# A change to a kernel

A Trainium2 kernel in raw Bass. Each change is traced through the code before it is run; then its result is given, and at the end why.

## The inputs

From the reference program:

~~~python
D_MODEL = 1024
BATCH = 1
SEQ = 256
DEPTH = 2
HEAD_DIM = 64
N_HEADS = 4
BRANCH_WIDTH = N_HEADS * HEAD_DIM
N_BRANCHES = 4
Q_BLOCK = 128
RMS_EPS = 1e-6
DSW_PATTERNS = ((128, 1), (512, 4), (2048, 16))
MLA_Q_RANK = 192
MLA_KV_RANK = 128
MLA_NOPE_DIM = 64
MLA_ROPE_DIM = 32
MLA_V_DIM = 64
ROPE_THETA = 10000.0
NSA_CMP_BLOCK = 32
NSA_CMP_STRIDE = 16
NSA_CMP_HIDDEN = 128
NSA_SEL_BLOCK = 64
NSA_TOP_N = 16
NSA_WINDOW = 512
NSA_KV_DIM = 64
NSA_FORCE_SCORE = 1e9
N_ALIBI_HEADS = 8
D_IN = sum(w for _, w in IN_SPLITS)
N_MIXERS = 2
N_ATTN_LAYERS = (DEPTH + 1) // 2
N_RWKV_LAYERS = DEPTH // 2
DA_HEADS = 8
DA_HEAD_DIM = D_MODEL // (2 * DA_HEADS)
DA_QBLOCK = 128
RMS_EPS_2 = 1e-5
RW_HEAD = 64
RW_HEADS = D_MODEL // RW_HEAD
RW_DECAY_LORA = max(32, int(round(1.8 * D_MODEL ** 0.5 / 32)) * 32)
RW_AAA_LORA = max(32, int(round(1.8 * D_MODEL ** 0.5 / 32)) * 32)
RW_MV_LORA = max(32, int(round(1.3 * D_MODEL ** 0.5 / 32)) * 32)
RW_GN_EPS = 64e-5
MOE_GROUPS = 4
def setup_inputs(seed=0):
    out = dict(first_inputs(seed))
    for name, value in second_inputs(seed + 1).items():
        if name != "x":
            out[name + "_2"] = value
    return out
def setup_inputs(seed=0):
    import zlib
    import numpy as np
    out = dict(_drawn_inputs(seed))
    spreads = {}
    factors = {'mla_q_norm': 7.563,
     'mla_kv_norm': 4.418,
     'nsa_b1': 8.0,
     'nsa_b2': 6.786,
     'b_merge': 8.0,
     'attn_subln_g_2': 6.259,
     'rw_w1_2': 8.0,
     'rw_w2_2': 8.0,
     'rw_a0_2': 5.66,
     'rw_k_k_2': 8.0,
     'rw_k_a_2': 7.034,
     'rw_lnx_g_2': 22.492,
     'rw_lnx_b_2': 24.318,
     'moe_rg_b_2': 8.0,
     'moe_re_b_2': 8.0}
    for name, (base, spread) in spreads.items():
        noise = np.random.default_rng([zlib.crc32(name.encode()), seed]).standard_normal(out[name].shape)
        drawn = base * np.exp(spread * noise) if base else spread * noise
        out[name] = __import__('jax').numpy.asarray(drawn.astype(out[name].dtype))
    for name, factor in factors.items():
        out[name] = (out[name] * factor).astype(out[name].dtype)
    return out
~~~

## The kernel

This version passes the check below. Parts that the changes do not touch are left out, as marked.

~~~python
import math
from contextlib import ExitStack
import numpy as np
import concourse.bass as bass
from concourse import mybir
F = mybir.dt.float32
ALU = mybir.AluOpType
ACT = mybir.ActivationFunctionType
AX = mybir.AxisListType.X
ADD, SUB, MUL, MAX, MIN = ALU.add, ALU.subtract, ALU.mult, ALU.max, ALU.min
P = 128
S = 256
D = 1024
NT = 2
KT = 8
# ... lines 16 to 26 left out
HORD = (0, 2, 1, 3)
# ... lines 28 to 39 left out
        for tt in range(NT):
            w = P * (tt + 1)
            out[f"{name}{tt}"] = full[:, tt * P:(tt + 1) * P, :w].transpose(1, 0, 2).reshape(P, 4 * w)
    per_tile("ba", np.stack([np.where(cnt > 0, lc - sl_a[h] * dist, NEG) for h in HORD]))
    per_tile("bc", np.stack([np.where(dist >= 0, -sl_c[h] * dist, NEG) for h in HORD]))
    per_tile("cz", np.stack([causal] * 4))
# ... lines 46 to 50 left out
    for tt in range(NT):
# ... lines 52 to 83 left out
class Done:
    def __init__(self, sem):
        self.sem, self.n, self.at, self.known = sem, 0, {}, False
# ... lines 87 to 97 left out
    def name(self, name):
        assert not self.known or self.at[name] == self.n, (name, self.at[name], self.n)
        self.at[name] = self.n
    def __call__(self, name):
        return self.sem, self.at[name] if self.known else 1
# ... lines 103 to 142 left out
class Chunks:
    def __init__(self, sems):
        self.sems, self.at = sems, {}
    def landed(self, name):
        k, _, count = self.at.get(name, (0, None, 16))
        return self.sems[k], count
# ... lines 149 to 152 left out
def bc(ap, shape):
    return ap.to_broadcast(shape)
def flat(a):
    return a.rearrange("p k s -> p (k s)")
def two(p, w):
    return p.rearrange("p (a n) -> p a n", a=2)[:, :, 0:w]
# ... lines 159 to 164 left out
def wcols(ap, kt, w):
    return ap[:, 0:kt * w].rearrange("p (k n) -> p k n", k=kt)
# ... lines 167 to 173 left out
def memory(nc, T, out, ctx):
# ... lines 175 to 180 left out
    m.T, m.out = T, out
    m.dve, m.act, m.pool, m.pe = Done(sem("dve_done")), Done(sem("act_done")), Done(sem("pool_done")), Done(sem("pe_done"))
    m.engines = (m.dve, m.act, m.pool, m.pe)
    m.ps = Slots([ctx.enter_context(nc.psum_tensor(f"ps{i}", [P, 1024], F))[:, :] for i in range(4)])
# ... lines 185 to 195 left out
    m.hT = sb("hT", 2 * D).rearrange("p (k s) -> p k s", k=KT)
# ... lines 197 to 199 left out
    at = [0]
    def carve(w):
        a = arena[:, at[0]:at[0] + w]
        at[0] += w
        assert at[0] <= 21868, at[0]
        return a
    tab = m.tab = {}
# ... lines 207 to 210 left out
        tab[k] = m.tcom[:, o:o + tabs[k].shape[1]]
# ... lines 212 to 214 left out
    m.idn = tab["idn"]
# ... lines 216 to 222 left out
    def rrow(name, w, off=0):
        return m.row[:, RO[name] + off:RO[name] + off + w]
# ... lines 225 to 232 left out
    m.vcol, m.rrow, m.sml, m.VO = vcol, rrow, sml, VO
    for k in FIRST_TABLES:
        tab[k] = carve(tabs[k].shape[1])
    m.w_uq = [carve(2 * 384).rearrange("p (k n) -> p k n", k=2) for _ in range(L1)]
    m.w_ukv = [carve(512) for _ in range(L1)]
# ... lines 238 to 246 stand in the diff
    f.tmp = carve(1024)
    f.qTc = carve(512).rearrange("p (j s) -> p j s", j=2)
    b0 = at[0]
    carve(2048)
    z0 = at[0]
    f.zb = [carve(1024), carve(512)]
    f.sgates = [a.rearrange("p a b -> p (a b)") for a in (m.mT, m.hb, m.lnr)] + [arena[:, b0:b0 + 2048]]
    at[0] = z0
    f.cq = carve(704).rearrange("p (t n) -> p t n", t=NT)
    f.cT = carve(768).rearrange("p (k s) -> p k s", k=3)
    at[0] = z0
    f.blk, f.kcv = carve(1024).rearrange("p (q a n) -> p q a n", q=32, a=2), carve(256)
    at[0] = b0
# ... lines 260 to 262 left out
    at[0] = b0
# ... lines 264 to 271 stand in the diff
    d.oT = carve(2048).rearrange("p (k s) -> p k s", k=KT)
    d.o = carve(2048).rearrange("p (t n) -> p t n", t=NT)
    d.tmp, d.lneg, d.sub = carve(256), carve(1), carve(1)
    at[0] = OWN
    d.qT, d.kT = (carve(2048).rearrange("p (h s) -> p h s", h=8) for _ in range(2))
    d.v = carve(2048).rearrange("p (t n) -> p t n", t=NT)
    d.Sb, d.Pb, d.PTb = ([carve(512), carve(1024)] for _ in range(3))
    d.S2, d.P2 = ([carve(512), carve(1024)] for _ in range(2))
    at[0] = 0
    e = m.moe = Memory()
    e.acc = m.mT.rearrange("p k s -> p (k s)").rearrange("p (t d) -> p t d", t=NT)
# ... lines 283 to 302 left out
    at[0] = OWN
    e.lent = [carve(SLOT) for _ in range(MORE)]
    at[0] = scratch
# ... lines 306 to 310 left out
    at[0] = 0
# ... lines 312 to 322 left out
    at[0] = OWN
# ... lines 324 to 334 left out
    r.S = [None, r.st.rearrange("p k n -> p (k n)"), tab["cz1"][:, 0:512], tab["cz1"][:, 512:1024]]
    return m
def tensor_program(t, m):
    pe, act, dve, pool = m.pe, m.act, m.dve, m.pool
    tab, idn, hT, x = m.tab, m.idn, m.hT, m.x
    ps = m.ps
    ps.restart()
    def mm(lst, name=None):
        for n, (o, l, r, first, last) in enumerate(lst):
            i = t.matmul(o, l, r, start=first, stop=last, skip_group_check=True)
            if n == len(lst) - 1:
                i.then_inc(*pe.one(name))
# ... lines 347 to 354 left out
    def tr(lst, name=None):
        for n, (o, a, e) in enumerate(lst):
            i = t.transpose(o, a, e)
            if n == len(lst) - 1:
                i.then_inc(*pe.one(name))
    def tile(name, *free):
        p, old = ps.take(name, *free)
        for engine, done in old:
            t.wait_ge(*engine(done))
        return p
    def proj_T(w, rhs, nk, outs):
        return [(o, w[:, k, c], rhs[:, k, :], k == 0, k == nk - 1) for o, c in outs for k in range(nk)]
    def proj_tok(lhs, w, nk, o, c):
        return [(o[i], lhs[:, k, i * P:(i + 1) * P], w[:, k, c], k == 0, k == nk - 1) for i in range(NT) for k in range(nk)]
# ... lines 369 to 374 stand in the diff
                p = tile(f"{T} score{i}", (dve, f"{T} sc{i}"))
                for engine, done in ready:
                    t.wait_ge(*engine(done))
                mm(score(p, i), f"{T} score{i}")
        def turned():
# ... lines 380 to 394 stand in the diff
        p = tile(n, (act, n + " out a"), (dve, n + " out b"))
        t.wait_ge(*dve(n + " scaled"))
        tr([(p[:, k * P:(k + 1) * P], m.hb[:, i, k * P:(k + 1) * P], idn) for k in range(KT)], n)
    def first_layer(l):
        f, L = m.first, f"l{l} "
# ... lines 400 to 403 left out
        def tok_major(name, wn, w, kw, c0, *free):
            p = tile(L + name, *free)
            o = p.rearrange("p (t n) -> p t n", t=NT)
            t.wait_ge(*m.w.landed(L + wn))
            mm(proj_tok(hT, wcols(m.w(L + wn), KT, kw), KT, [o[:, i, 0:w] for i in range(NT)], slice(c0, c0 + w)), L + name)
        def heads_T(name, wn, kw, c0, n, *free):
            p = tile(L + name, *free)
            t.wait_ge(*m.w.landed(L + wn))
            mm(proj_T(wcols(m.w(L + wn), KT, kw), hT, KT,
                      [(p[:, i * 256:(i + 1) * 256], slice(c0 + i * P, c0 + (i + 1) * P)) for i in range(2 * n)]), L + name)
        def fill(n=2):
            for _ in range(n):
                g = len(gates)
                gates.append(g)
                wn, name = L + f"merge{g // 2}", L + f"gate{g}"
# ... lines 419 to 424 left out
                if g % 2 == 0:
                    p = tile(name, (act, name + " p1"), (dve, name + " out"))
                    t.wait_ge(*m.w.landed(wn))
# ... lines 428 to 434 left out
                else:
# ... lines 436 to 438 left out
                    t.wait_ge(*pool(L + f"gate{g - 1} s4"))
                    part(3, s2, b22, 3)
        def score_qk(q, k):
            def go(p, i):
                SL = P * (i + 1)
# ... lines 444 to 454 stand in the diff
            for half in range(2):
# ... lines 456 to 462 stand in the diff
            return lambda h, s: q[:, s, h * 64:(h + 1) * 64]
        if l == 0:
# ... lines 465 to 484 stand in the diff
        if l == 0:
            t.wait_ge(m.first_landed, m.n_first)
        scores, turned, values = attn(L + "a", score_qk(qT, lambda hh, j: kT[64 * hh:64 * hh + 64, j]), place(v),
# ... lines 488 to 498 stand in the diff
            for k, (o_, w) in enumerate(((0, 128), (128, 64), (192, 128))) for i in range(NT)], L + "b cT")
# ... lines 500 to 518 left out
        def score_b(p, i):
            SL, tk = P * (i + 1), slice(i * P, (i + 1) * P)
# ... lines 521 to 523 left out
        wv = wcols(m.w(L + "in4"), KT, 396)
        p = tile(L + "c k", (act, L + "c kw"))
        t.wait_ge(*m.w.landed(L + "in4"))
        lst = [(p[:, 512 * n:512 * n + 256], wv[:, k, P * n:P * n + P], hT[:, k, :], k == 0, k == 7) for n in range(2) for k in range(KT)]
# ... lines 528 to 540 left out
        t.wait_ge(*m.w.landed(L + "nsa1"))
# ... lines 542 to 544 left out
        values_b()
# ... lines 546 to 552 stand in the diff
        values()
        p = tile(L + "c kc", (dve, L + "c vc"))
        t.wait_ge(*dve(L + "c hid"))
        lst = [(p[64 * hh:64 * hh + 64, 0:32], m.w2n[l][:, 0, :], f.hid[:, 0, :], True, True) for hh in range(2)]
# ... lines 557 to 559 left out
        for i in (1, 0):
            tk = slice(i * P, (i + 1) * P)
            p = tile(L + f"n score{i}", (dve, L + f"n sc{i}"))
            t.wait_ge(*dve(L + "c vc"))
            mm([(p[:, hh * 512 + j * 32:hh * 512 + j * 32 + 32], f.qTc[64 * hh:64 * hh + 64, j, tk],
                 f.kcd[64 * hh:64 * hh + 64, :], True, True) for j in range(2) for hh in range(2)], L + f"n score{i}")
# ... lines 566 to 580 stand in the diff
        values()
        for s in range(2):
            w = S - s * P
            p = tile(L + f"d z{s}", (dve, L + f"d z{s}"))
# ... lines 585 to 594 stand in the diff
        sp, lst = f.sp, []
        for u in range(4):
            o = p[:, u * 256:(u + 1) * 256]
            lst.append((o, tab["upp"], sp[0][:, u * 256:(u + 1) * 256], True, False))
# ... lines 599 to 603 left out
# ... lines 604 to 619 stand in the diff
        merge(3)
        for i in range(NT):
            p = tile(L + f"out{i}", (dve, L + f"x{i}"))
            ws = [wcols(m.w(L + f"wout{half}"), KT, 512) for half in range(2)]
            for half in range(2):
                t.wait_ge(*m.w.landed(L + f"wout{half}"))
# ... lines 626 to 639 left out
    def product(n, srcT, i, ks, *ready, halves=range(2)):
        name = f"{n} out{i}"
        if ks[0] == 0 and halves[0] == 0:
            tile(name, (dve, f"{n} ln{i}"))
            ps.held.add(ps.of[name])
            for half in range(2):
                t.wait_ge(*m.w.landed(f"{n} wo{half}"))
# ... lines 647 to 663 left out
    def diff_attention():
        d = m.diff
        units = [(g, i) for g in range(4) for i in (1, 0)]
        def opened(n, first, last, *free):
            if first:
                tile(n, *free)
                ps.held.add(ps.of[n])
                t.wait_ge(*m.w.landed(n))
# ... lines 672 to 679 left out
        def proj_v(half, i, ks=range(KT)):
# ... lines 681 to 687 left out
        def score(g, i):
            SL, n = P * (i + 1), f"da{g}{i} score"
# ... lines 690 to 697 left out
            p = tile(n + "tr", (act, n + "pt"))
            t.wait_ge(*dve(n + "a"))
            tr([(p[:, c * P:(c + 1) * P], a[:, c * P:(c + 1) * P], idn) for c in range(2 * (i + 1))], n + "tr")
        def values(g, i):
            n = f"da{g}{i} "
            p = tile(n + "pv", (act, n + "o"))
            t.wait_ge(*act(n + "pt"))
# ... lines 705 to 711 left out
        def oT(i, half):
            name = f"da oT{i}{half}"
            p = tile(name, (act, name + " out a"), (dve, name + " out b"))
            t.wait_ge(*dve(f"da o{i}{half} normed"))
# ... lines 716 to 770 left out
    def moe(l):
# ... lines 772 to 782 left out
        pg, pt = psum[2], psum[3]
# ... lines 784 to 794 left out
        def first_round(pr, q):
            gv = wcols(m.w(M + f"{pr} gu{q}"), 2, 2 * D)
            xp = e.xe[pr // 2 % 2].rearrange("p (k e n) -> p k e n", k=KT, e=4)
            t.wait_ge(*m.w.landed(M + f"{pr} gu{q}"))
# ... lines 799 to 811 left out
        def several(pr, before, R):
# ... lines 813 to 840 left out
            dst = (psum[0][:, 512:1024], psum[1][:, 0:512], psum[1][:, 512:1024])
# ... lines 842 to 859 left out
            for q in range(2):
                t.wait_ge(*m.w.landed(wd[q]))
# ... lines 862 to 1001 left out
        ps.free = [((dve, M + "end"), (act, M + "experts"))] * 4
# ... lines 1003 to 1009 left out
    def rwkv():
        r = m.rw
        B = blocks(m)
# ... lines 1013 to 1033 left out
        lv = wcols(m.w("rw lora1"), KT, 288)
# ... lines 1035 to 1040 left out
        mm([o for k in range(KT) for o in ((p[0:64, 0:256], lv[:, k, 0:64], r.xb[:, k, :], k == 0, k == 7),
                                           (p[64:128, 512:768], lv[:, k, 64:128], r.xc[:, k, :], k == 0, k == 7))], "rw wa")
# ... lines 1043 to 1058 left out
        lst = [(p[:, 0:256], lv[:, k, 128:256], r.xb[:, k, :], k == 0, k == 7) for k in range(KT)]
# ... lines 1060 to 1099 left out
        def summed(left, n, step):
            for i in range(NT):
                if step > 1:
                    t.wait_ge(*dve(f"rw{i} {n}{step - 1} out"))
                quads(i, f"{n}{step}", B[i][left], B[i]["X" if step > 1 else "Y"], dve)
# ... lines 1105 to 1127 left out
        for i in range(NT):
            t.wait_ge(*act(f"rw{i} sq d out"))
# ... lines 1130 to 1198 left out
        def scan(c):
            name = f"rw scan{c}"
            p = tile(name, (dve, f"rw S{c + 1}"))
            t.wait_ge(*dve(f"rw S{c}"))
# ... lines 1203 to 1205 left out
        def seen(i, chunks):
# ... lines 1207 to 1209 left out
            for c in chunks:
                t.wait_ge(*dve(f"rw S{2 * i + c}"))
            mm([(blk_of(p, c, 8 * a + k), r.rT[64 * a:64 * a + 64, k, i * P + 64 * c:i * P + 64 * c + 64],
                 blk_of(r.S[2 * i + c], a, k), True, True) for k in range(KT) for c in chunks for a in range(2)], name)
        def oT(i, half):
            name = f"rw oT{i}{half}"
            p = tile(name, (act, name + " out"))
            t.wait_ge(*dve(f"rw o{i}{half} normed"))
# ... lines 1218 to 1259 left out
def vector_program(v, m):
    pe, act, dve, pool = m.pe, m.act, m.dve, m.pool
    tab, x, ps, sml, vcol, rrow = m.tab, m.x, m.ps, m.sml, m.vcol, m.rrow
# ... lines 1263 to 1265 left out
    def tt(o, a, b, op, name=None):
        after_own()
        v.tensor_tensor(o, a, b, op).then_inc(*dve.one(name))
# ... lines 1269 to 1283 left out
    def cp(o, a, name=None):
        after_own()
        v.tensor_copy(o, a).then_inc(*dve.one(name))
# ... lines 1287 to 1298 left out
    def norm_in(l, i):
        n = f"norm{l}{i}"
        ss = sml(n, 1)
        if l:
            v.wait_ge(*pe(f"l0 out{i}"))
# ... lines 1304 to 1306 left out
        v.wait_ge(*act(n + " sq"))
# ... lines 1308 to 1325 left out
    def sums(n, T, guard):
        sm = sml(f"{T} sm{n}", 4)
        v.wait_ge(*act(f"{T} exp{n}"))
        if guard:
# ... lines 1330 to 1355 stand in the diff
        def merge(b):
            for half in range(2):
                n = L + f"merge{b}{half}"
                sg = f.sgates[b][:, 1024 * half:1024 * half + 1024]
                v.wait_ge(*pe(n))
                v.wait_ge(*act(L + f"gate{4 * b + 2 * half + 1} out"))
                tt(sg, sg, ps(n), MUL, n + " out")
# ... lines 1363 to 1370 stand in the diff
                g = len(gates)
                gates.append(g)
                name, p = L + f"gate{g}", ps(L + f"gate{g}")
# ... lines 1374 to 1388 left out
            norm_in(l, i)
        v.wait_ge(*pe(L + "a v"))
        cp(f.v, two(ps(L + "a v"), 512)[:, :, 0:256], L + "a v")
        v.wait_ge(*act(L + "a gate sigmoid"))
        tt(gate, two(ps(L + "a v"), 512)[:, :, 256:512], tmp[:, 0:512].rearrange("p (t n) -> p t n", t=NT), MUL, L + "a gate")
        cq, cT, qk, rp = f.cq, f.cT, f.qk, f.rp
        v.wait_ge(*pe(L + "b c"))
# ... lines 1396 to 1409 stand in the diff
        ts(ss[:, 2:4], ss[:, 2:4], 1.0 / 128, 1e-6, MUL, ADD, L + "b ms")
        v.wait_ge(*act(L + "b rms"))
        rec(ss, ss)
        for i in range(NT):
            ts(cq[:, i, 0:192], cq[:, i, 0:192], ss[:, i:i + 1], None, MUL, None)
            ts(cq[:, i, 192:320], cq[:, i, 192:320], ss[:, 2 + i:3 + i], None, MUL, None, L + "b cq normed" if i else None)
        gate_of("b gate")
        p = ps(L + "b cT")
        v.wait_ge(*pe(L + "b cT"))
        ts(cT[:, 0, :], p[:, 0:256], vcol("qn", 2 * l), None, MUL, None)
        ts(cT[0:64, 1, :], p[0:64, 256:512], vcol("qn", 2 * l + 1, slice(0, 64)), None, MUL, None)
        ts(cT[:, 2, :], p[:, 512:768], vcol("kvn", l), None, MUL, None, L + "b cT")
        for i in range(NT):
            cp(qk[:, 8 + 4 * i:12 + 4 * i, :], bc(cq[:, i, 320:352].unsqueeze(1), [P, 4, 32]))
# ... lines 1424 to 1437 left out
        ms(tmp[:, 0:512], 0.0)
        p = ps(L + "b rT")
        v.wait_ge(*pe(L + "b rT"))
        cp(f.rT, p[:, 0:256])
# ... lines 1442 to 1448 stand in the diff
        v.wait_ge(*pe(L + "c v"))
# ... lines 1450 to 1452 left out
        v.wait_ge(*act(L + "c kw"))
        for q in range(2):
            for a in range(2):
                h = slice(64 * a, 64 * a + 64)
                tt(f.blk[h, 16 * q:16 * q + 16, a, 0:15], f.kcv[h, 16 * q:16 * q + 240].rearrange("p (n q) -> p q n", q=16),
# ... lines 1458 to 1470 stand in the diff
        h15 = hid[:, :, 0:15]
# ... lines 1472 to 1478 left out
        ts(cg, cg, 1.0, None, ADD, None)
        rec(cg, cg)
        v.wait_ge(*act(L + "c gelu"))
# ... lines 1482 to 1494 stand in the diff
        ts(f.kcd, p[:, 0:32], vcol("nb2", l), None, ADD, None)
# ... lines 1496 to 1518 stand in the diff
        zb, sp, lg = f.zb, f.sp, f.lg
        for s in range(2):
            w = S - s * P
# ... lines 1522 to 1529 stand in the diff
            stt(sp[s], zb[s], 0.0, lg[s], MAX, ADD)
            tt(zb[s], zb[s], sp[s], SUB)
# ... lines 1532 to 1538 stand in the diff
        tt(zb[0], zb[0], ps(L + "d sum0"), SUB, L + "d s0")
        v.wait_ge(*pe(L + "d sum1"))
        tt(zb[1], zb[1], ps(L + "d sum1")[:, 0:512], SUB, L + "d s1")
        fill()
        v.wait_ge(*act(L + "d exp"))
        for s in range(2):
            w = S - s * P
            l4 = lg[s].rearrange("p (u n) -> p u n", u=4)
# ... lines 1547 to 1554 stand in the diff
        fill(4)
        merge(3)
    def final_norm(i):
        n = f"fn{i}"
        ss = sml(n, 1)
        v.wait_ge(*pe(f"l1 out{i}"))
        tt(x[:, i, :], x[:, i, :], ps(f"l1 out{i}"), ADD, f"l1 x{i}")
        v.wait_ge(*act(n + " sq"))
# ... lines 1563 to 1590 left out
    def diff_attention():
# ... lines 1592 to 1603 left out
        def front(g, i):
            n = f"da{g}{i}"
            if g > 1:
                v.wait_ge(*pe(f"da{g - 2}{i} tr"))
            scores("", n, ps(f"da{g}{i} score"), (d.Sb, d.S2)[g % 2][i], P * (i + 1), 0.125, tab[f"cz{i}"], False)
        def back(g, i):
            n, SL = f"da{g}{i}", P * (i + 1)
            Sb, Pb = (d.Sb, d.S2)[g % 2][i], (d.Pb, d.P2)[g % 2][i]
            ri = sums("", n, False)
# ... lines 1613 to 1618 left out
        def squares(i, half):
            o4, h4, ss = heads(i, half, d.o), heads(i, half, m.hb), sml(f"da o{i}{half}", 4)
# ... lines 1621 to 1624 left out
        def normed(i, half):
            o4, ss = heads(i, half, d.o), sml(f"da o{i}{half}", 4)
            v.wait_ge(*act(f"da o{i}{half} rms"))
            rec(ss, ss)
            tt(o4, o4, bc(ss.unsqueeze(2), [P, 4, 128]), MUL, f"da o{i}{half} normed")
# ... lines 1630 to 1683 left out
    def gates_of(l):
# ... lines 1685 to 1688 left out
        v.wait_ge(*act(M + "gates exp"))
# ... lines 1690 to 1698 left out
    def moe(l):
        e, M = m.moe, f"moe{l} "
        acc, pos, gates, psum = e.acc, e.pos, e.gates, ps.tiles
        ts(pos, e.sel, -1000.0, 1000.0, MUL, ADD)
        gate_in(l)
        pg, pt = psum[2], psum[3]
# ... lines 1705 to 1719 left out
        def next_four(pr, buf, way):
            if pr // 2 + 1 < E // 4:
                v.wait_ge(*pe(way + "gather"))
                cp(e.xe[(pr // 2 + 1) % 2][:, 512 * (pr % 2):512 * (pr % 2) + 512], buf[:, 0:512])
                if pr % 2:
                    v.wait_ge(*pe(way + "gatesT"))
# ... lines 1726 to 1746 left out
        def added(i, before, pr):
            if i:
                return dve.to(before + 32, M + f"{pr + 1} all in")
            return dve.to(before + 30, M + "acc0") if pr == E // 2 - 1 else dve.one()
        def several(pr, before, R):
# ... lines 1752 to 1781 left out
            v.tensor_tensor(acc[:, 0, :], acc[:, 0, :], psum[1], ADD).then_inc(*added(0, before, pr))
            v.wait_ge(*pe(N + "out"))
            after_own()
            v.tensor_tensor(acc[:, 1, :], acc[:, 1, :], psum[0], ADD).then_inc(*added(1, before, pr))
# ... lines 1786 to 1788 left out
        v.wait_ge(*pool(M + "acc zero"))
# ... lines 1790 to 1844 left out
        ss = sml(f"{M} ss0", 2)
# ... lines 1846 to 1864 left out
    def rwkv():
        r = m.rw
        hT, xx, kT, kk, aT, Lc, lw, rT = m.hT, r.xx, r.kT, r.kk, r.aT, r.Lc, r.lw, r.rT
        B = blocks(m)
# ... lines 1869 to 1933 left out
        def summed(n, step):
            for i in range(NT):
                add(i, f"{n}{step}", "X" if step < 3 else "Y")
# ... lines 1937 to 1964 left out
        def norm(i, half, parts=(0, 1)):
            cols, heads = slice(512 * half, 512 * half + 512), slice(8 * half, 8 * half + 8)
            y, sq, n = m.hb[:, i, cols], B[0]["Dm"][:, cols], f"rw o{i}{half}"
# ... lines 1968 to 1999 left out
        def seen(i, rows):
            y4 = m.hb[rows, i, :].rearrange("p (k a n) -> p a k n", k=KT, a=2)
            v.wait_ge(*pe(f"rw{i} y1"))
            v.wait_ge(*act(f"rw{i} y0"))
# ... lines 2004 to 2026 left out
def scalar_program(s, m):
    pe, act, dve = m.pe, m.act, m.dve
    T, tab, x, ps, sml, vcol = m.T, m.tab, m.x, m.ps, m.sml, m.vcol
# ... lines 2030 to 2032 left out
    def fn(o, a, f, name=None, bias=None, scale=1.0, acc=None):
        after_own()
        k = {"scale": scale}
        if bias is not None:
            k["bias"] = bias
        if acc is not None:
            k["accum_out"] = acc
        s.activation(o, a, f, **k).then_inc(*act.one(name))
    def cp(o, a, name=None):
        after_own()
        s.activation(o, a, ACT.Copy).then_inc(*act.one(name))
    def norm_in(l, i):
        n = f"norm{l}{i}"
        ss = sml(n, 1)
        if l:
            s.wait_ge(*dve(f"l0 x{i}"))
# ... lines 2049 to 2056 left out
        for k in range(4):
            fn(m.hT[:, k, i * P:(i + 1) * P], p[:, k * P:(k + 1) * P], ACT.Copy, n + " out a" if k == 3 else None,
               scale=vcol("norm_g", 8 * l + k))
    def exps(n, T, Sb, Pb, SL):
        mx, sm = sml(f"{T} mx{n}", 4), sml(f"{T} sm{n}", 4)
        s.wait_ge(*dve(f"{T} mx{n}"))
        for u in range(4):
            fn(Pb[:, u * SL:(u + 1) * SL], Sb[:, u * SL:(u + 1) * SL], ACT.Exp, f"{T} exp{n}" if u == 3 else None,
               bias=mx[:, u:u + 1], acc=sm[:, u:u + 1])
# ... lines 2066 to 2068 left out
    def first_layer(l):
        f, L, gates = m.first, f"l{l} ", []
        tmp = f.tmp
        def sigmoid_of(n, done, c0=0, t0=0):
            s.wait_ge(*pe(L + n))
            s.wait_ge(*dve(done))
            fn(tmp[:, t0:t0 + 512].rearrange("p (t n) -> p t n", t=NT), two(ps(L + n), c0 + 256)[:, :, c0:c0 + 256], ACT.Sigmoid,
               L + (n if n.endswith("gate") else n[0] + " gate") + " sigmoid")
# ... lines 2077 to 2095 left out
        def powers(T, was):
            for i in (1, 0):
                if was:
                    s.wait_ge(*pe(f"{was} tr{i}"))
                exps(str(i), T, m.Sb[i], m.Pb[i], P * (i + 1))
# ... lines 2101 to 2110 stand in the diff
        heads_out("a qk", ((f.qT, "a qT"), (f.kT, "a kT")))
        fill(1)
        powers(L + "a", None)
        fill(1)
        turned(L + "a")
        fill(1)
        cq, ss = f.cq, sml(L + "b ss", 4)
        s.wait_ge(*dve(L + "a gate"))
        s.wait_ge(*dve(L + "b cq"))
        for i in range(NT):
            fn(tmp[:, 0:192], cq[:, i, 0:192], ACT.Square, acc=ss[:, i:i + 1])
            fn(tmp[:, 0:128], cq[:, i, 192:320], ACT.Square, L + "b sq" if i else None, acc=ss[:, 2 + i:3 + i])
# ... lines 2123 to 2129 stand in the diff
        cp(f.qT, p[:, 0:512].rearrange("p (j s) -> p j s", j=2))
# ... lines 2131 to 2145 left out
        g1, g2 = (tmp[:, o:o + 32].rearrange("p (a n) -> p a n", a=2)[:, :, 0:15] for o in (0, 32))
# ... lines 2147 to 2153 stand in the diff
        for i in (1, 0):
            s.wait_ge(*pe(L + f"s tr{i}"))
            exps(str(i), L + "n", m.Sb[i], m.Pb[i], 32)
# ... lines 2157 to 2167 stand in the diff
            s.wait_ge(*dve(L + f"d abs{i}"))
            fn(lg[i], lg[i], ACT.Exp, scale=-1.0)
        for i in range(2):
            fn(lg[i], lg[i], ACT.Ln, L + f"d ln{i}", bias=1.0)
# ... lines 2172 to 2183 stand in the diff
        s.wait_ge(*dve(f"l1 x{i}"))
        fn(m.hb[:, i, :], x[:, i, :], ACT.Square, n + " sq", acc=ss)
# ... lines 2186 to 2200 left out
    def diff_attention():
# ... lines 2202 to 2223 left out
        def turned(g, i):
            n = f"da{g}{i} "
            s.wait_ge(*pe(n + "tr"))
            cp(d.PTb[i][:, 0:2 * P * (i + 1)], ps(n + "tr")[:, 0:2 * P * (i + 1)], n + "pt")
        def values(g, i):
            n = f"da{g}{i} "
            s.wait_ge(*pe(n + "pv"))
            cp(d.o[:, i, 2 * g * P:(2 * g + 2) * P], ps(n + "pv")[:, 0:256], n + "o")
# ... lines 2232 to 2280 left out
    def moe(l):
# ... lines 2282 to 2287 left out
        pg, pt = psum[2], psum[3]
        def next_four(pr, buf, way):
            if pr % 2 and pr // 2 + 1 < E // 4:
                s.wait_ge(*pe(way + "gatesT"))
# ... lines 2292 to 2365 left out
        ss, mv, y = sml(f"{M} ss0", 2), sml(f"{M} 1 mv", 2), e.acc[:, 0, :]
# ... lines 2367 to 2379 left out
    def rwkv():
        r = m.rw
        B = blocks(m)
# ... lines 2383 to 2395 left out
        for half in range(2):
            for n_, dst, bias in (("lw", r.lw, "w0"), ("aT", r.aT, "a0")):
                n = f"rw {n_}{half}"
                s.wait_ge(*pe(n))
                for c in range(4):
                    fn(dst[:, 4 * half + c, :], ps(n)[:, c * 256:(c + 1) * 256], ACT.Sigmoid, n if c == 3 else None,
                       bias=vcol(bias, 4 * half + c))
# ... lines 2403 to 2426 left out
        def out(i, n, dst, mark=" out"):
# ... lines 2428 to 2493 left out
        L = f"l{l} "
# ... lines 2495 to 2546 left out
    T, pe, act, dve = m.T, m.pe, m.act, m.dve
# ... lines 2548 to 2558 left out
        m.w.at[name] = (k, ring[k], 16 * count[k])
    def cols(name, ap, c0, w, freed, kt=KT):
# ... lines 2561 to 2566 left out
        for dst, src in parts:
# ... lines 2568 to 2572 left out
        for dst, src in ((m.row, T["rows"]), (m.tfirst, T["tfirst"]), (m.tab["cz0"], T["cz0"]), (m.tab["cz1"], T["cz1"]),
                         (m.rw36, T["wr"])):
# ... lines 2575 to 2580 left out
        L, win = f"l{l} ", T["w_in"][l]
        gate = [0]
# ... lines 2583 to 2622 left out
    for name, c0 in (("v0", 2048), ("q0", 0), ("k0", 1024), ("q1", 512), ("k1", 1536), ("v1", 2560)):
# ... lines 2624 to 2674 left out
        for _ in range(2):
# ... lines 2676 to 2776 left out
    T = {k: nc.dram_tensor(f"in_{k}", a.shape, mybir.dt.from_np(a.dtype), kind="ExternalInput").ap() for k, a in arrays.items()}
# ... lines 2778 to 2781 left out
~~~

## The check

Each version is built for the chip and then run in the instruction-level simulator with its race detector on. The run must end, and the outputs must be finite and agree with the reference within bounds. A version can fail by a data race, a semaphore race, a deadlock, NaN or inf, wrong values, a read of memory that it has not written, or a refusal by the build. The simulator fills memory that was never written with NaN and refuses most reads of bytes that still belong to an earlier tile.

## Change 1, to the kernel above

~~~diff
--- before.py
+++ after.py
@@ -238,9 +238,11 @@
     m.w2n = [carve(128).rearrange("p (a n) -> p a n", a=2) for _ in range(L1)]
     m.posT = [carve(32) for _ in range(L1)]
     m.tfirst = arena[:, 0:at[0]]
-    m.Sb, m.Pb, m.PTb = ([carve(512), carve(1024)] for _ in range(3))
+    m.Sb, m.Pb = ([carve(512), carve(1024)] for _ in range(2))
+    m.PT = [carve(1024).rearrange("p (u n) -> p u n", u=4), carve(512).rearrange("p (u n) -> p u n", u=4)]
+    m.PTn = flat(m.PT[0])[:, 0:S]
     f = m.first = Memory()
-    f.gate, f.y = (carve(512).rearrange("p (t n) -> p t n", t=NT) for _ in range(2))
+    f.gate = carve(512).rearrange("p (k s) -> p k s", k=2)
     f.yT = [carve(512).rearrange("p (k s) -> p k s", k=2) for _ in range(4)]
     f.qT, f.kT = (carve(512).rearrange("p (j s) -> p j s", j=2) for _ in range(2))
     f.v = carve(512).rearrange("p (t n) -> p t n", t=NT)
@@ -264,8 +266,6 @@
     f.cg = carve(24).rearrange("p (t n) -> p t n", t=NT)
     f.hid = carve(64).rearrange("p (a n) -> p a n", a=2)
     f.kcd, f.vcb = carve(32), carve(256)
-    at[0] = b0 + 512
-    f.ob = carve(512).rearrange("p (t n) -> p t n", t=NT)
     f.sp, f.lg = [m.Sb[1], m.Sb[0]], [m.Pb[1], m.Pb[0]]
     at[0] = 0
     d = m.diff = Memory()
@@ -369,6 +369,8 @@
     def tile_T(name, src, i):
         p = tile(name, (act, name + " out a"), (dve, name + " out b"))
         tr([(p[:, k * P:(k + 1) * P], src[:, i, k * P:(k + 1) * P], idn) for k in range(KT)], name)
+    def head(p, h):
+        return p[64 * (h % 2):64 * (h % 2) + 64, S * (h // 2):S * (h // 2) + S]
     def attn(T, score, vals, *ready):
         def scores():
             for i in (1, 0):
@@ -380,15 +382,15 @@
             for i in (1, 0):
                 p = tile(f"{T} tr{i}", (act, f"{T} pt{i}"))
                 p4 = m.Pb[i][:, 0:4 * P * (i + 1)].rearrange("p (u n) -> p u n", u=4)
-                t.wait_ge(*act(f"{T} exp{i}"))
+                t.wait_ge(*dve(f"{T} pn{i}"))
                 tr([(p[:, (u * (i + 1) + s) * P:(u * (i + 1) + s + 1) * P], p4[:, u, s * P:(s + 1) * P], idn)
                     for u in range(4) for s in range(i + 1)], f"{T} tr{i}")
         def values():
+            p = tile(f"{T} pv", (dve, f"{T} o"))
             for i in (1, 0):
-                p = tile(f"{T} pv{i}", (dve, f"{T} o{i}"))
                 t.wait_ge(*act(f"{T} pt{i}"))
-                mm([(p[:, u * 64:(u + 1) * 64], m.PTb[i][:, (u * (i + 1) + s) * P:(u * (i + 1) + s + 1) * P], vals(h, s), s == 0, s == i)
-                    for u, h in enumerate(HORD) for s in range(i + 1)], f"{T} pv{i}")
+            mm([(head(p, h)[:, s * P:S], vals(h, s), m.PT[s][:, HORD.index(h), :], s == 0, s == 1)
+                for k in range(2) for s in range(2) for h in (2 * k, 2 * k + 1)], f"{T} pv")
         return scores, turned, values
     def norm_in(l, i):
         n = f"norm{l}{i}"
@@ -444,11 +446,11 @@
                 return [(p[:, hh * 512 + j * SL:hh * 512 + (j + 1) * SL], q[64 * hh:64 * hh + 64, j, i * P:(i + 1) * P],
                          k(hh, j)[:, 0:SL], True, True) for j in range(2) for hh in range(2)]
             return go
-        def finish_branch(b):
-            p = tile(L + f"yT{b}", (act, L + f"yT{b} out"))
-            t.wait_ge(*dve(L + f"y{b}"))
-            tr([(p[:, k * 256 + i * P:k * 256 + i * P + P], f.y[:, i, k * P:(k + 1) * P], idn)
-                for k in range(2) for i in range(NT)], L + f"yT{b}")
+        def gate_T(name, wn, kw, c0):
+            p = tile(L + name, (dve, L + name))
+            t.wait_ge(*m.w.landed(L + wn))
+            mm(proj_T(wcols(m.w(L + wn), KT, kw), hT, KT, [(p[:, 512 * n:512 * n + 256], slice(c0 + n * P, c0 + n * P + P)) for n in range(2)]),
+               L + name)
         def merge(b):
             wn = L + f"branch{b}"
             w = wcols(m.w(wn), 2, D)
@@ -456,7 +458,7 @@
                 name = L + f"merge{b}{half}"
                 p = tile(name, (dve, name + " out"))
                 t.wait_ge(*m.w.landed(wn))
-                t.wait_ge(*act(L + f"yT{b} out"))
+                t.wait_ge(*dve(L + f"y{b}"))
                 mm(proj_T(w, f.yT[b], 2, [(p[:, n * 256:(n + 1) * 256], slice((4 * half + n) * P, (4 * half + n + 1) * P))
                                           for n in range(4)]), name)
         def place(q):
@@ -465,20 +467,32 @@
             norm_in(l, 0)
             mm([(ps.tiles[3][:, 0:256], m.mT[:, 0, 0:P], m.mT[:, 1, :], True, True) for _ in range(4)], "warm on")
         pv = tile(L + "a v", (dve, L + "a gate"))
-        lv = proj_tok(hT, wcols(m.w(L + "in1"), KT, 512), KT, [pv[:, 512 * i:512 * i + 512] for i in range(NT)], slice(0, 512))
+        wv = wcols(m.w(L + "in1"), KT, 512)
+        def a_v(i, ks):
+            mm([(pv[:, 512 * i:512 * i + 256], hT[:, k, i * P:(i + 1) * P], wv[:, k, 0:256], k == 0, k == KT - 1) for k in ks],
+               L + f"a v{i}" if ks[-1] == KT - 1 else None)
+        def a_gate(i, n, ks):
+            mm([(pv[:, 256 + 512 * n + i * P:256 + 512 * n + i * P + P], wv[:, k, 256 + n * P:256 + n * P + P], hT[:, k, i * P:(i + 1) * P],
+                 k == 0, k == KT - 1) for k in ks], L + f"a gate{i}{n}" if ks[-1] == KT - 1 else None)
         h_ready(0)
         if l == 0:
             t.wait_ge(m.half_landed, 16)
-            mm(lv[:4])
+            a_v(0, range(4))
+            a_gate(0, 1, range(4))
         t.wait_ge(*m.w.landed(L + "in1"))
-        mm(lv[4 if l == 0 else 0:KT], L + "a v0")
+        a_v(0, range(4 if l == 0 else 0, KT))
+        a_gate(0, 1, range(4 if l == 0 else 0, KT))
+        a_gate(0, 0, range(KT))
         norm_in(l, 1)
         pc = tile(L + "b c", (dve, L + "b cq"))
         lc = proj_tok(hT, wcols(m.w(L + "in2"), KT, 352), KT, [pc[:, 512 * i:512 * i + 352] for i in range(NT)], slice(0, 352))
         t.wait_ge(*m.w.landed(L + "in2"))
         mm(lc[:KT], L + "b c0")
         h_ready(1)
-        mm(lv[KT:], L + "a v")
+        a_v(1, range(KT))
+        for n in range(2):
+            a_gate(1, n, range(KT))
+        pe.name(L + "a v")
         mm(lc[KT:], L + "b c")
         heads_T("a qk", "in0", 512, 0, 2, (act, L + "a kT"))
         fill(1)
@@ -488,11 +502,10 @@
                                       (act, L + "a kT"), (dve, L + "a v"))
         scores()
         fill(1)
+        gate_T("b gate", "in3", 512, 0)
         turned()
         fill(1)
         values()
-        tok_major("b gate", "in3", 256, 512, 0, (dve, L + "b gate"))
-        finish_branch(0)
         p = tile(L + "b cT", (dve, L + "b cT"))
         t.wait_ge(*dve(L + "b cq normed"))
         tr([(p[0:w, k * 256 + i * P:k * 256 + i * P + P], f.cq[:, i, o_:o_ + w], idn)
@@ -546,7 +559,6 @@
         t.wait_ge(*dve(L + "c cmp copy"))
         mm([(p[:, 512:544], f.tmp[:, 64:192], tab["fold"], True, True)], L + "c cmpT")
         fill(1)
-        finish_branch(1)
         ps.held.discard(ps.of[L + "c cmp"])
         turned()
         fill(1)
@@ -566,15 +578,15 @@
         heads_T("d q", "in5", 512, 256, 1, (act, L + "d qT"))
         for i in (1, 0):
             p = tile(L + f"n tr{i}", (act, L + f"n pt{i}"))
-            t.wait_ge(*act(L + f"n exp{i}"))
+            t.wait_ge(*dve(L + f"n pn{i}"))
             tr([(p[:, 0:P], m.Pb[i][:, 0:P], idn)], L + f"n tr{i}")
         scores, turned, values = attn(L + "w", score_qk(f.qTc, lambda hh, j: f.kwd[64 * hh:64 * hh + 64, :]), lambda h, s: f.vw[:, s, :],
                                       (act, L + "c qT"), (dve, L + "c vw"))
         scores()
+        p = tile(L + "n pv", (dve, L + "n o"))
         for i in (1, 0):
-            p = tile(L + f"n pv{i}", (dve, L + f"n o{i}"))
             t.wait_ge(*act(L + f"n pt{i}"))
-            mm([(p[:, 0:256], m.PTb[i][:, 0:P], f.vcb, True, True)], L + f"n pv{i}")
+        mm([(p[:, S * k:S * k + S], f.vcb[:, k * P:k * P + P], m.PTn, True, True) for k in range(2)], L + "n pv")
         heads_T("d k", "in6", 512, 0, 1, (act, L + "d kT"))
         turned()
         tok_major("d v", "in6", 256, 512, 256, (dve, L + "d v"))
@@ -585,10 +597,9 @@
             t.wait_ge(*act(L + "d kT"))
             mm([(p[:, hh * 512 + j * w:hh * 512 + (j + 1) * w], kT[64 * hh:64 * hh + 64, j, s * P:(s + 1) * P],
                  qT[64 * hh:64 * hh + 64, j, s * P:S], True, True) for j in range(2) for hh in range(2)], L + f"d z{s}")
-        tok_major("c gate", "in5", 256, 512, 0, (dve, L + "c gate"))
-        tok_major("d gate", "in7", 256, 256, 0, (dve, L + "d gate"))
+        gate_T("c gate", "in5", 512, 0)
+        gate_T("d gate", "in7", 256, 0)
         fill(1)
-        finish_branch(2)
         p = tile(L + "d sum0", (dve, L + "d s0"))
         p2 = tile(L + "d sum1", (dve, L + "d s1"))
         t.wait_ge(*dve(L + "d sp"))
@@ -604,16 +615,9 @@
         p = tile(L + "d pv", (dve, L + "y3"))
         t.wait_ge(*dve(L + "d a"))
         t.wait_ge(*dve(L + "d v"))
-        lst = []
-        for i in range(NT):
-            for u, h in enumerate(HORD):
-                for s in range(i + 1):
-                    w = S - s * P
-                    lst.append((p[:, i * 512 + h * 64:i * 512 + (h + 1) * 64], f.lg[s][:, u * w + (i - s) * P:u * w + (i - s + 1) * P],
-                                v[:, s, h * 64:(h + 1) * 64], s == 0, s == i))
-        mm(lst, L + "d pv")
+        mm([(head(p, h)[:, s * P:S], v[:, s, h * 64:(h + 1) * 64], f.lg[s].rearrange("p (u n) -> p u n", u=4)[:, HORD.index(h), :],
+             s == 0, s == 1) for k in range(2) for s in range(2) for h in (2 * k, 2 * k + 1)], L + "d pv")
         fill(2)
-        finish_branch(3)
         merge(1)
         merge(2)
         fill(4)
@@ -1330,26 +1334,28 @@
             ts(sm, sm, 1e-30, None, MAX, None)
         rec(sm, sm, f"{T} ri{n}")
         return sm
-    def attn(T, was, scale, bias, dst):
-        ri = {}
+    def normed(n, T, SL, guard, gated=None):
+        ri = sums(n, T, guard)
+        if gated is not None:
+            tt(ri.rearrange("p (a j) -> p a j", a=2), ri.rearrange("p (a j) -> p a j", a=2), gated, MUL)
+        p4 = m.Pb[int(n)][:, 0:4 * SL].rearrange("p (u n) -> p u n", u=4)
+        tt(p4, p4, bc(ri.unsqueeze(2), [P, 4, SL]), MUL, f"{T} pn{n}")
+    def attn(T, was, scale, bias, into):
         def scored():
             for i in (1, 0):
                 if was:
                     v.wait_ge(*act(f"{was} exp{i}"))
                 scores(str(i), T, ps(f"{T} score{i}"), m.Sb[i], P * (i + 1), scale, bias(i), False)
-        def summed():
+        def summed(gated=None):
             for i in (1, 0):
-                ri[i] = sums(str(i), T, False)
+                normed(str(i), T, P * (i + 1), False, gated and gated(i))
         def outputs():
-            for i in (1, 0):
-                d4 = dst(i).rearrange("p (j a) n -> p a j n", j=2)
-                v.wait_ge(*pe(f"{T} pv{i}"))
-                tt(d4, ps(f"{T} pv{i}")[:, 0:256].rearrange("p (a j n) -> p a j n", a=2, j=2),
-                   bc(ri[i].rearrange("p (a j) -> p a j", a=2).unsqueeze(3), [P, 2, 2, 64]), MUL, f"{T} o{i}")
+            v.wait_ge(*pe(f"{T} pv"))
+            into(ps(f"{T} pv")[:, 0:512].rearrange("p (k s) -> p k s", k=2), f"{T} o")
         return scored, summed, outputs
     def first_layer(l):
         f, L = m.first, f"l{l} "
-        y, gate, tmp = f.y, f.gate, f.tmp
+        gate, tmp = f.gate, f.tmp
         def gate_of(n, t0=0):
             v.wait_ge(*act(L + n + " sigmoid"))
             tt(gate, two(ps(L + n), 256), tmp[:, t0:t0 + 512].rearrange("p (t n) -> p t n", t=NT), MUL, L + n)
@@ -1363,8 +1369,14 @@
                 if b:
                     m3 = f.sgates[0][:, 1024 * half:1024 * half + 1024]
                     tt(m3, m3, sg, ADD, L + f"merged{half}" if b == 3 else None)
-        def y4(i):
-            return y[:, i, :].rearrange("p (h n) -> p h n", h=4)
+        def gated_into(b):
+            return lambda o, name: (tt(f.yT[b], o, gate, MUL, name), dve.name(L + f"y{b}"))
+        def copied(o, name):
+            cp(f.yT[2], o, name)
+        def added(o, name):
+            tt(f.yT[2], f.yT[2], o, ADD, name)
+        def way(g):
+            return lambda i: f.cg[:, i, :].rearrange("p (j a g) -> p a j g", j=2, a=2)[:, :, :, g]
         gates = []
         def fill(n=1):
             for _ in range(n):
@@ -1396,14 +1408,13 @@
         cp(cq, two(ps(L + "b c"), 352), L + "b cq")
         if l == 0:
             v.wait_ge(m.first_landed, m.n_first)
-        scored, summed, outputs = attn(L + "a", None if l == 0 else "l0 w", 0.125, lambda i: tab[f"ba{i}"], y4)
+        scored, summed, outputs = attn(L + "a", None if l == 0 else "l0 w", 0.125, lambda i: tab[f"ba{i}"], gated_into(0))
         fill()
         scored()
         fill()
         summed()
         fill()
         outputs()
-        tt(y, y, gate, MUL, L + "y0")
         ss = sml(L + "b ss", 4)
         v.wait_ge(*act(L + "b sq"))
         ts(ss[:, 0:2], ss[:, 0:2], 1.0 / 192, 1e-6, MUL, ADD)
@@ -1442,7 +1453,7 @@
         krm = tmp[:, 0:512].rearrange("p (j s) -> p j s", j=2)
         for u in range(4):
             cp(krm[32 * u:32 * u + 32, u % 2, :], p[32 * u:32 * u + 32, 256:512], L + "b krm" if u == 3 else None)
-        scored, summed_b, outputs_b = attn(L + "b", L + "a", 96.0 ** -0.5, lambda i: tab[f"cz{i}"], y4)
+        scored, summed_b, outputs_b = attn(L + "b", L + "a", 96.0 ** -0.5, lambda i: tab[f"cz{i}"], gated_into(1))
         scored()
         o = ps(L + "c v").rearrange("p (t n) -> p t n", t=NT)
         cg, hid = f.cg, f.hid
@@ -1458,13 +1469,12 @@
                    bc(m.posT[l][h, 16 * q:16 * q + 16].unsqueeze(2), [64, 16, 15]), ADD, L + "c blk" if q and a else None)
         summed_b()
         fill()
-        scored, summed, outputs = attn(L + "s", L + "b", 0.125, lambda i: tab[f"bc{i}"], y4)
+        scored, summed, outputs = attn(L + "s", L + "b", 0.125, lambda i: tab[f"bc{i}"], copied)
         scored()
         p = ps(L + "c cmp")
         v.wait_ge(*pe(L + "c cmp"))
         cp(tmp[:, 64:192], p[:, 0:P], L + "c cmp copy")
         outputs_b()
-        tt(y, y, gate, MUL, L + "y1")
         v.wait_ge(*pe(L + "c cmpT"))
         ms(hid, 0.0)
         g1, g2 = (tmp[:, o_:o_ + 32].rearrange("p (a n) -> p a n", a=2)[:, :, 0:15] for o_ in (0, 32))
@@ -1482,13 +1492,9 @@
         ts(g2, g2, 1.0, None, ADD, None)
         rec(g2, g2)
         tt(h15, h15, g2, MUL, L + "c hid")
+        summed(way(1))
         fill()
-        summed()
         fill()
-        y8 = y.rearrange("p t (h n) -> p (t h) n", h=4)
-        o4 = f.ob.rearrange("p t (h n) -> p (t h) n", h=4)
-        gg = [cg.rearrange("p t (h g) -> p (t h) g", g=3)[:, :, g:g + 1] for g in range(3)]
-        v.wait_ge(*pe(L + "yT1"))
         outputs()
         p = ps(L + "c kc")
         v.wait_ge(*pe(L + "c kc"))
@@ -1496,23 +1502,18 @@
         ms(f.vcb, 0.0)
         for u in range(4):
             r = slice(32 * u, 32 * u + 32)
-            tt(f.vcb[r, u * 64:u * 64 + 64], p[r, 512:576], rrow("nb2v", 64, 64 * l)[r], ADD, L + "c vc" if u == 3 else None)
-        tt(y8, y8, bc(gg[1], [P, 8, 64]), MUL)
+            tt(f.vcb[r, HORD[u] * 64:HORD[u] * 64 + 64], p[r, 512:576], rrow("nb2v", 64, 64 * l)[r], ADD, L + "c vc" if u == 3 else None)
         fill()
         for i in (1, 0):
             v.wait_ge(*act(f"{L}s exp{i}"))
             scores(str(i), L + "n", ps(L + f"n score{i}"), m.Sb[i], 32, 0.125, tab[f"cm{i}"], True)
-        ri = {i: sums(str(i), L + "n", True) for i in (1, 0)}
-        scored, summed, outputs = attn(L + "w", L + "n", 0.125, lambda i: tab[f"bc{i}"], lambda i: f.ob[:, i, :].rearrange("p (h n) -> p h n", h=4))
+        for i in (1, 0):
+            normed(str(i), L + "n", 32, True, way(0)(i))
+        scored, summed, outputs = attn(L + "w", L + "n", 0.125, lambda i: tab[f"bc{i}"], added)
         scored()
-        for i in (1, 0):
-            v.wait_ge(*pe(L + f"n pv{i}"))
-            tt(f.ob[:, i, :].rearrange("p (j a n) -> p a j n", j=2, a=2),
-               ps(L + f"n pv{i}")[:, 0:256].rearrange("p (a j n) -> p a j n", a=2, j=2),
-               bc(ri[i].rearrange("p (a j) -> p a j", a=2).unsqueeze(3), [P, 2, 2, 64]), MUL, L + f"n o{i}")
-        tt(o4, o4, bc(gg[0], [P, 8, 64]), MUL)
-        tt(y8, y8, o4, ADD)
-        summed()
+        summed(way(2))
+        v.wait_ge(*pe(L + "n pv"))
+        added(ps(L + "n pv")[:, 0:512].rearrange("p (k s) -> p k s", k=2), L + "n o")
         v.wait_ge(*pe(L + "d v"))
         cp(f.v, two(ps(L + "d v"), 256), L + "d v")
         outputs()
@@ -1522,8 +1523,6 @@
             v.wait_ge(*pe(L + f"d z{s}"))
             ts(zb[s].rearrange("p (a n) -> p a n", a=2), two(ps(L + f"d z{s}"), 2 * w), 0.125, None, MUL, None, L + f"d z{s}")
             stt(lg[s], zb[s], -1.0, zb[s], MUL, MAX, L + f"d abs{s}")
-        tt(o4, o4, bc(gg[2], [P, 8, 64]), MUL)
-        tt(y8, y8, o4, ADD)
         for s in range(2):
             w = S - s * P
             v.wait_ge(*act(L + f"d ln{s}"))
@@ -1532,7 +1531,7 @@
             sp4 = sp[s].rearrange("p (u n) -> p u n", u=4)
             tt(sp4, sp4, bc(tab[f"st{s}"].unsqueeze(1), [P, 4, w]), MUL, L + "d sp" if s else None)
         gate_of("c gate")
-        tt(y, y, gate, MUL, L + "y2")
+        tt(f.yT[2], f.yT[2], gate, MUL, L + "y2")
         gate_of("d gate", 512)
         fill()
         v.wait_ge(*pe(L + "d sum0"))
@@ -1547,8 +1546,7 @@
             tt(l4, l4, bc(tab[f"st{s}"].unsqueeze(1), [P, 4, w]), MUL, L + "d a" if s else None)
         merge(0)
         v.wait_ge(*pe(L + "d pv"))
-        v.wait_ge(*pe(L + "yT2"))
-        tt(y, two(ps(L + "d pv"), 256), gate, MUL, L + "y3")
+        tt(f.yT[3], ps(L + "d pv")[:, 0:512].rearrange("p (k s) -> p k s", k=2), gate, MUL, L + "y3")
         fill(2)
         merge(1)
         merge(2)
@@ -2101,10 +2099,10 @@
         def turned(T):
             for i in (1, 0):
                 s.wait_ge(*pe(f"{T} tr{i}"))
-                cp(m.PTb[i], ps(f"{T} tr{i}")[:, 0:512 * (i + 1)], f"{T} pt{i}")
-        def finish_branch(b):
-            s.wait_ge(*pe(L + f"yT{b}"))
-            cp(f.yT[b], ps(L + f"yT{b}")[:, 0:512].rearrange("p (k s) -> p k s", k=2), L + f"yT{b} out")
+                p4 = ps(f"{T} tr{i}")[:, 0:512 * (i + 1)].rearrange("p (u s n) -> p u s n", u=4, s=i + 1)
+                for k in range(i + 1):
+                    dst = m.PT[k] if k else m.PT[0][:, :, i * P:(i + 1) * P]
+                    cp(dst, p4[:, :, k], f"{T} pt{i}" if k == i else None)
         for i in range(NT):
             norm_in(l, i)
         sigmoid_of("a v", L + "a v", 256)
@@ -2123,7 +2121,6 @@
         s.wait_ge(*dve(L + "b ms"))
         fn(ss, ss, ACT.Sqrt, L + "b rms")
         sigmoid_of("b gate", L + "a gate")
-        finish_branch(0)
         heads_out("c q", ((f.qTc, "c qT"),))
         p = ps(L + "b qk")
         s.wait_ge(*pe(L + "b qk"))
@@ -2147,7 +2144,6 @@
         s.wait_ge(*dve(L + "c gelu in"))
         fn(g2, g1, ACT.Exp, L + "c gelu", scale=-2.0 * 0.7978845608028654)
         fill(1)
-        finish_branch(1)
         turned(L + "s")
         fill(1)
         fill(1)
@@ -2157,11 +2153,10 @@
         heads_out("d q", ((f.qT, "d qT"),))
         for i in (1, 0):
             s.wait_ge(*pe(L + f"n tr{i}"))
-            cp(m.PTb[i][:, 0:P], ps(L + f"n tr{i}")[:, 0:P], L + f"n pt{i}")
+            cp(m.PTn[:, i * P:(i + 1) * P], ps(L + f"n tr{i}")[:, 0:P], L + f"n pt{i}")
         powers(L + "w", L + "n")
         heads_out("d k", ((f.kT, "d kT"),))
-        for i in (1, 0):
-            s.wait_ge(*pe(L + f"n pv{i}"))
+        s.wait_ge(*pe(L + "n pv"))
         turned(L + "w")
         lg, zb = f.lg, f.zb
         for i in range(2):
@@ -2172,12 +2167,10 @@
         sigmoid_of("c gate", L + "c hid")
         sigmoid_of("d gate", L + "c hid", t0=512)
         fill(1)
-        finish_branch(2)
         s.wait_ge(*dve(L + "d s1"))
         for i in range(2):
             fn(lg[i], zb[i], ACT.Exp, L + "d exp" if i else None)
         fill(3)
-        finish_branch(3)
         fill(4)
     def final_norm(i):
         n, ss = f"fn{i}", sml(f"fn{i}", 1)
~~~

### Trace

1. Hunks, in order.
 - Memory: `m.PTb` (512 + 1024) goes. `m.PT` is 1024 as [4,256] plus 512 as [4,128], and `m.PTn` is the first 256 columns of `m.PT[0]`. `f.y` and `f.ob` go, and `f.gate` becomes (k s).
 - PE: `head`; `turned` waits for `dve pn{i}`; `values` is one transposed product `pv`; `finish_branch` gives way to `gate_T`; merge waits for `dve y{b}`.
 - PE: `a_v` and `a_gate` split the `a v` tile; b gate moves before `turned()`; n pv, the c and d gates and d pv are transposed.
 - DVE: `normed` scales `m.Pb`, with gates from `way(g)`; outputs go to `f.yT`; `vcb` columns use `HORD[u]`.
 - ACT: `turned` scatters into `m.PT`; `finish_branch` is removed; n pt goes to `PTn`; one wait on n pv remains.

2. Space. The PT family keeps 1536 columns, the y/gate pair drops 512, and `f.ob` was an overlay. The arena does not grow, so this closes.

3. `turned` on ACT. For i=1, PSUM is (u s n) with s=2. k=0 goes to `PT[0][:, :, 128:256]`; k=1 goes to `PT[1]` and is named pt1. For i=0, k=0 goes to `PT[0][:, :, 0:128]`, named pt0. All of both tiles is written before `values`, which waits on pt1 and pt0.

4. `values`, bits. Columns 0:512 form one bank. Could a start erase an open group? The order for k=0 is: s=0 start for h=0 (partitions 0-63) and h=1 (64-127), then s=1 adds into columns 128:256 of both. Only then does k=1 start at columns 256:512. The Trainium skill's PSUM page says `first_mm` clears bits over bank × written quadrants and leaves data, so k=0 is already finished. The two halves are in different quadrants. Closed by `for k in range(2) for s in range(2) for h in (2 * k, 2 * k + 1)`.

5. `a v` tile. Bank 0 holds a_v(0) at 0:256 and a_gate n=0 at 256:512; bank 1 holds a_v(1) and a_gate n=1. In layer 0, a_v(0, 0..3) opens bank 0 and a_gate(0,1,0..3) opens bank 1; both finish with k=4..7 before a_gate(0,0) starts in bank 0. After the norm, a_v(1), a_gate(1,0) and a_gate(1,1) each run whole. No two groups are open in one bank. `pe.name(L + "a v")` takes the count after the last of them. The first-half weights read are k=0..3, the same as the old `lv[:4]`.

6. Gate layout. a_gate puts feature block n at 256+512n and tokens at i*128, so `two(..., 512)[:, :, 256:512]` is [k, token]. `gate_T` writes 512n:512n+256, read by `two(..., 256)`. Both agree with `f.yT` as (k s).

7. Reuse of `PT[0]` by `PTn`. ACT writes `PTn` after pe n tr, which PE issues after s `values()`. The skill's PSUM page says matmuls complete in program order, so the old reads are done. `turned(L + "w")` overwrites it only after `s.wait_ge(*pe(L + "n pv"))`. Closed.

8. `m.Pb` is rewritten in place by DVE after `act exp`, PE waits for `dve pn`, and the next exp waits for pe tr (`powers`). Write, read and overwrite are ordered.

9. Removed waits. `pe yT1` and `pe yT2` protected `y`, which no longer exists. `f.yT[2]` is written only by DVE (copied, added twice, times gate), and merge waits for `dve y2`; `gated_into` names y0 and y1. `gate` is overwritten by b gate after the a outputs, and by c gate after outputs_b. Closed.

10. Slot order. b gate now takes a PSUM slot before `turned()`, and DVE releases it after the a outputs, which need `a pv`. Could `a pv` be given that slot? `Slots.take` and the tile use of odd `fill` calls are left out, so this cannot be decided from the printed lines.

11. Head order of the probabilities. A score lies at `hh * 512 + j * SL`, so u = 2*hh + j, with q rows 64*hh in block j, i.e. head 2j+hh. u = 0,1,2,3 gives heads 0,2,1,3, which is `HORD`. `HORD.index(h)` in `values` and d pv, and the `HORD[u] * 64` columns of `vcb`, agree with that. For n pv, `vcb[:, k * P:...]` gives features of block k, rows (u n) match `PTn`.

12. Head order of the NSA gates. Old code: `cg.rearrange("p t (h g) -> p (t h) g", g=3)` multiplied y8, whose heads were natural because the old `outputs` wrote through `"p (j a) n -> p a j n"`. So cg column 3h+g belongs to natural head h, and nothing in the diff rearranges cg.

13. New code: `way(g)` returns `rearrange("p (j a g) -> p j a g", j=2, a=2)[:, :, :, g]`, indexed [j, a], natural head 2j+a. `normed` multiplies it by `ri.rearrange("p (a j) -> p a j", a=2)`, indexed [a, j]. Is the pairing right? Both are [P,2,2], so the build has nothing to object to. By position:
 - [0,0]: ri u=0 (head 0) × gate of head 0.
 - [0,1]: ri u=1 (head 2) × cg [j=0, a=1], column 3+g, gate of head 1.
 - [1,0]: ri u=2 (head 1) × cg [j=1, a=0], column 6+g, gate of head 2.
 - [1,1]: head 3 × gate of head 3.
 Heads 1 and 2 get each other's gates.

14. Does a later step undo the swap? The scaled rows are transposed in u order, and `values` places u=1 at head 2, u=2 at head 1. `copied` and `added` keep that place. The swap applies to all three calls, `way(1)`, `way(0)` and `way(2)`, on both token tiles. The gates are per-token, per-head sigmoids of a projection, so heads 1 and 2 differ in general. Half of `f.yT[2]` is scaled by the wrong finite factors and passes through merge(2) into x and everything after it.

15. d pv. `lg[0]` has width 1024 as [4,256] and `lg[1]` 512 as [4,128]; keys lie on partitions, so they serve directly as moving operand. s=1 fills 128:256. Correct.

16. Weighing. Certain on every schedule: the head 1/2 gate swap in the NSA branch, finite, with no race or missing write. Slot placement for b gate stays open on unseen lines and would be a deadlock if it failed. How loose the bounds are is not shown, but a swap of whole gates over half the heads of a branch should exceed them. The forecast is a run that ends with finite outputs off the reference.

Verdict before the run: it gives wrong values (chance of passing: 6 in 100).

### Result

The version deadlocked.

~~~text
DeadlockException: Deadlock detected!
simulate(): machine quiescent with 5 timeline(s) still parked — deadlock:
  Core 0: PE waits for DVE, DVE waits for PE.
  The program has branches, so an instruction said to be still to come may never run.
  Core 0: PE is stuck at I-5860 (EventSemaphore, just before kernel.py:344): dve_done (Sem100) is 38 and must be >= 47. DVE I-31679 (TensorTensor, kernel.py:1272) would add 1, but comes 1 instruction after I-31678, where DVE is stuck; 2553 more instructions would add to it.
  Core 0: DVE is stuck at I-31678 (EventSemaphore, just before kernel.py:1272): pe_done (Sem103) is 31 and must be >= 32. PE I-5868 (Matmult, kernel.py:344) would add 1, but comes 8 instructions after I-5860, where PE is stuck; 2380 more instructions would add to it.
  Core 0: SP is stuck at I-73 (DMACopy, kernel.py:2562): pe_done (Sem103) is 31 and must be >= 34. PE I-5868 (Matmult, kernel.py:344) would add 1, but comes 8 instructions after I-5860, where PE is stuck; 2380 more instructions would add to it.
  Core 0: PL is stuck at I-643 (EventSemaphore, just before kernel.py:2507): pe_done (Sem103) is 31 and must be >= 36. PE I-5868 (Matmult, kernel.py:344) would add 1, but comes 8 instructions after I-5860, where PE is stuck; 2380 more instructions would add to it.
  Core 0: ACT is stuck at I-944 (EventSemaphore, just before kernel.py:2038): dve_done (Sem100) is 38 and must be >= 41. DVE I-31679 (TensorTensor, kernel.py:1272) would add 1, but comes 1 instruction after I-31678, where DVE is stuck; 2553 more instructions would add to it.
~~~

## Trying a fix

Step 10 left this open. DVE stands at 38 before the `tt` of the a outputs. From there: that `tt` 39, two `ts` to `b ms` 41 (ACT's number), `rec` 42, four `ts` on `cq` 46, `b gate` 47. So PE's 47 is the release of `b gate`, while DVE's 32 is the last of the eight matmuls of `a pv`. After `b gate` come `tr1`, `tr0`, a gate tile and `a pv`: with four tiles, likely reused in turn, `a pv` gets that slot. The early `gate_T` line set it off. `f.gate` still serves the a outputs, so DVE cannot release sooner; the product must follow `values()`, its old place. Steps 12 to 14 name a second fault, swapped gates, mended in `way`.

~~~diff
--- before.py
+++ after.py
@@ -503,8 +503,8 @@
         scores()
         fill(1)
-        gate_T("b gate", "in3", 512, 0)
         turned()
         fill(1)
         values()
+        gate_T("b gate", "in3", 512, 0)
         p = tile(L + "b cT", (dve, L + "b cT"))
         t.wait_ge(*dve(L + "b cq normed"))
@@ -1377,4 +1377,5 @@
             tt(f.yT[2], f.yT[2], o, ADD, name)
         def way(g):
+            return lambda i: f.cg[:, i, :].rearrange("p (j a g) -> p a j g", j=2, a=2)[:, :, :, g]
             return lambda i: f.cg[:, i, :].rearrange("p (j a g) -> p a j g", j=2, a=2)[:, :, :, g]
         gates = []
~~~

`a pv` is now issued before `b gate` takes a tile, so its slot wait no longer names work behind the a outputs. Later tiles wait for `b gate` only after `b cT`, whose DVE work follows it anyway. The return put first in `way` yields [a, j], matching `ri`. The left-out placement of `turned` for branch b, which now waits for DVE, and hidden overlays remain the risk; a pass is more likely than not. Chance of passing: 77 in 100.

The patched version passed the check.

The pass confirms that the cycle is gone (the patched version was not run on a chip). The patch cures it but gives up issuing `b gate` ahead of `turned()`. "DVE cannot release sooner" and "must follow `values()`" are false: a second gate buffer, with `gate_of` and its sigmoid moved ahead of `outputs()`, should also serve. The forecast on tiles after `b cT` guessed at left-out lines. "A second fault, swapped gates, mended in `way`" is false too: `way` in change 1 already has `"p (j a g) -> p a j g"`, which is [a, j]. The `way` edit puts an identical return in front of it and changes nothing, so the moved `gate_T` line alone removed the deadlock.

## Why change 1 failed

A slot taken again waits for its last reader, and that reader must not stand behind the new tile's result, in its own engine's order or through a wait on another engine. Before the change, `values()` took its tiles ahead of `b gate`, so this release could stand behind the a outputs. The waits are in the program, so a chip would hang too (not run); the debugging page of the Trainium skill lists unsatisfiable semaphore waits as a cause of hangs.

The trace in hindsight. Step 10 asked the right question, "Could `a pv` be given that slot?", and then dropped it as undecidable. `take` is not printed, but `range(4)` and the printed order of takes made the cycle likely enough to weigh in the forecast.

Step 9 recorded that `b gate` overwrites `gate` "after the a outputs" and closed it as safe for the data; that same order is half of the cycle.

Step 12 holds, but step 13 misquotes the diff. The line in change 1 reads `rearrange("p (j a g) -> p a j g", j=2, a=2)[:, :, :, g]`, indexed [a, j] like `ri`, so its [0,1] is natural head 2 and its [1,0] is natural head 1, as in `ri`. No gates are swapped. Step 14, which carries the swap on to `f.yT[2]`, and step 16, which calls it certain and forecasts wrong values, are therefore false. The patched version computes the same `way` and passed.

To carry over. When a tile's product is issued earlier in a rotation of four PSUM slots, find the later tile that gets the same slot (four takes later if the slots go in turn and none is held) and check that the consumer that frees the slot does not wait for that later tile, either in its own engine's order or through another engine. If it does, one cure is to move the consumer with the producer, giving what it overwrites a second buffer; another is to leave the producer behind the later tile.
